# A change to a kernel

A Trainium2 kernel in raw Bass. Each change is traced through the code before it is run; then its result is given, and at the end why.

## The inputs

From the reference program:

~~~python
D_MODEL = 1024
BATCH = 1
SEQ = 512
DEPTH = 1
HEAD_DIM = 64
N_HEADS = 8
N_KV_HEADS = 2
GROUP = N_HEADS // N_KV_HEADS
WINDOW = 128
BLOCK = 128
ATTN_SCALE = HEAD_DIM ** -0.5
ATTN_WIDTH = N_HEADS * HEAD_DIM
KV_WIDTH = N_KV_HEADS * HEAD_DIM
CONV_GROUPS = 8
CONV_WIDTH = CONV_GROUPS * 64
CONV_K = 3
IN_WIDTH = ATTN_WIDTH + 2 * KV_WIDTH + 3 * CONV_WIDTH + 2 * D_MODEL
D_FF = 2816
FFN_CONV_K = 3
NORM_EPS = 1e-5
DEPTH_2 = 2
CHUNK = 64
MIX_WIDTH = D_MODEL
ATT_HEADS = 8
ATT_HEAD_DIM = 64
ATT_WIDTH = ATT_HEADS * ATT_HEAD_DIM
LEFT_CHUNKS = 8
BAND = (LEFT_CHUNKS + 1) * CHUNK
REL_CLIP = 256
RET_HEADS = 4
RET_HEAD_DIM = 128
RET_WIDTH = RET_HEADS * RET_HEAD_DIM
SPLIT_WIDTHS = (ATT_WIDTH, ATT_WIDTH, ATT_WIDTH, ATT_WIDTH,
                RET_WIDTH, RET_WIDTH, RET_WIDTH, RET_WIDTH)
IN_WIDTH_2 = sum(SPLIT_WIDTHS)
EPS = 1e-6
ROPE_BASE = 10000.0
NEG_INF = -1e30
_drawn_inputs = setup_inputs
def setup_inputs(seed=0):
    out = dict(first_inputs(seed))
    for name, value in second_inputs(seed + 1).items():
        if name != "x":
            out[name + "_2"] = value
    return out
def setup_inputs(seed=0):
    import zlib
    import numpy as np
    out = dict(_drawn_inputs(seed))
    spreads = {}
    factors = {'sinks': 7.599, 'ffn_norm': 2.922, 'rel_bias_2': 8.0, 'final_gain_2': 2.867}
    for name, (base, spread) in spreads.items():
        noise = np.random.default_rng([zlib.crc32(name.encode()), seed]).standard_normal(out[name].shape)
        drawn = base * np.exp(spread * noise) if base else spread * noise
        out[name] = __import__('jax').numpy.asarray(drawn.astype(out[name].dtype))
    for name, factor in factors.items():
        out[name] = (out[name] * factor).astype(out[name].dtype)
    return out
~~~

## The kernel

This version passes the check below. Parts that the changes do not touch are left out, as marked.

~~~python
import numpy as np
import concourse.bass as bass
from concourse import mybir
from contextlib import ExitStack
def block_then_hybrid_layers(
    nc, x, mix_norm, w_in, b_in, sinks, conv_w, w_attn_branch, w_conv_branch, w_out, ffn_norm, w_up,
    ffn_conv_w, w_down, final_norm, positions_2, norm_gain_2, w_in_2, w_out_2, rel_rev, final_gain_2,
    const_a, const_d, out,
):
    F32 = mybir.dt.float32
    F32R = mybir.dt.float32r
    I32 = mybir.dt.int32
# ... lines 13 to 17 left out
    class Line(Counter):
# ... lines 19 to 21 left out
        def put(self, ins, after, done, step):
            need = {}
            for tok in flat(after):
                src, val = tok
# ... lines 26 to 30 left out
            self.items.append(([(s.sem, v) for s, v in need.items()], ins, done, step))
            return (done, done.n) if done is not None else None
        def play(self, e):
            for waits, ins, done, step in self.items:
# ... lines 35 to 37 left out
                if done is not None:
                    i.then_inc(done.sem, step)
# ... lines 40 to 48 left out
    with ctx:
        sem = lambda n: ctx.enter_context(nc.semaphore(n))
        PE, DV, AC, PO, SP = (Line(sem("s_" + n)) for n in ("pe", "dve", "act", "pool", "sp"))
# ... lines 52 to 60 left out
        NRAW, NW = 3, 4
        RAW = sb("raw", NRAW * 1024)
        WHI = sb("whi", NW * 1024, F32R)
        WLO = sb("wlo", NW * 1024, F32R)
# ... lines 65 to 88 left out
        XMH, XML, PA, PTA, ZC, ROWS, RX, MASK = pool_plan("a_", [
# ... lines 90 to 92 left out
        _, UB, CB = pool_plan("f_", [("sums", 2048, F32), ("u", 4 * 514, F32), ("c", 4 * 512, F32)])
# ... lines 94 to 97 left out
        SUMS = at("sums", 1024, pool_off)
# ... lines 99 to 102 left out
        RS = at("rs", 512, x1_off + 4 * (4096 + 7 * 512))
# ... lines 104 to 106 left out
        YB = at("yb", 512, pool_off - 4 * 512)
        PS = [ctx.enter_context(nc.psum_tensor(f"ps{i}", [128, 512], F32)) for i in range(8)]
        bank_free = {i: [] for i in range(8)}
        def claim(bank):
            free, bank_free[bank] = bank_free[bank], None
            assert free is not None, bank
            return free
# ... lines 114 to 121 left out
        def f32(ap):
            return ap.bitcast(F32)
        def act(o, i, func=ACT.Copy, scale=1.0, bias=None, accum=None, after=()):
            kw = {"scale": scale}
            if bias is not None:
                kw["bias"] = bias
            if accum is not None:
                kw["accum_out"] = accum
            return AC.put(lambda e: e.activation(o, i, func, **kw), after, AC, 1)
        def tt(o, a, b, op, after=(), on=DV):
            return on.put(lambda e: e.tensor_tensor(o, a, b, op), after, on, 1)
        def stt(o, a, s, b, op0, op1, after=()):
            return DV.put(lambda e: e.scalar_tensor_tensor(o, a, s, b, op0, op1), after, DV, 1)
# ... lines 135 to 138 left out
        def copy(o, a, after=(), on=DV):
            return on.put(lambda e: e.tensor_copy(o, a), after, on, 1)
        def ttr(o, a, b, op0, op1, init, accum, after=()):
            return DV.put(lambda e: e.tensor_tensor_reduce(o, a, b, 1.0, init, op0, op1, accum), after, DV, 1)
        def blocks(o, i, after=()):
            return DV.put(lambda e: e.transpose(o, i), after, DV, 1)
        def add_up(o, i, after=()):
            return DV.put(lambda e: e.tensor_reduce(o, i, mybir.AxisListType.X, ALU.add), after, DV, 1)
        def memset(o, v, after=(), on=PO):
            return on.put(lambda e: e.memset(o, v), after, on, 1)
        def mm(o, l, r, start, stop, after=(), mark=False):
            return PE.put(lambda e: e.matmul(o, l, r, start=start, stop=stop), after, PE if mark else None, 1)
        def tr(o, i, ident, after=(), mark=False):
            return PE.put(lambda e: e.transpose(o, i, ident), after, PE if mark else None, 1)
        def dma(o, i, done, after=()):
# ... lines 154 to 157 left out
        def begin(work):
            n = next(work, None)
            if n is not None:
                later(n, work)
# ... lines 162 to 165 left out
        def hook():
            n_prod[0] += 1
            if n_prod[0] % 8 == 0:
                step()
# ... lines 170 to 172 left out
        def halves_later(hi, lo, src, after, free=()):
# ... lines 174 to 181 left out
            def take(self):
                self.i += 1
                k = self.ids[self.i % len(self.ids)]
                free, self.free[k] = self.free[k], None
                assert free is not None
                return k, self.aps[k], free
# ... lines 188 to 194 left out
        def plan_fm(w, m, k0=0, nk=8, on_pool=False):
            plan.append(([(0, nk, kview(w)[:, k0:k0 + nk, 128 * m:128 * m + 128])], nk, 128, on_pool))
        def plan_tm(w, k0, c0, nk, n):
            plan.append(([(0, nk, kview(w)[:, k0:k0 + nk, c0:c0 + n])], nk, n, False))
        raw_sems = [Counter(sem(f"s_raw{i}")) for i in range(NRAW)]
        class Stream:
# ... lines 201 to 203 left out
            def load(self):
# ... lines 205 to 208 left out
                parts, nk, nc_, _ = plan[i]
                base = 1024 * (i % NRAW)
                for k0, k1, src in parts:
                    dst = RAW[:, base + k0 * nc_:base + k1 * nc_].rearrange("p (k c) -> p k c", c=nc_)
                    self.raw[i] = dma(dst, src, raw_sems[i % NRAW], after=self.lo_read.get(i - NRAW, ()))
            def split(self):
                i = self.n_split
                if i >= len(plan):
                    return
                self.n_split += 1
                parts, nk, nc_, on_pool = plan[i]
                n = nk * nc_
                raw = RAW[:, 1024 * (i % NRAW):1024 * (i % NRAW) + n]
                hi = WHI[:, 1024 * (i % NW):1024 * (i % NW) + n]
                lo = WLO[:, 1024 * (i % NW):1024 * (i % NW) + n]
                free = self.done.get(i - NW, ())
                self.hi[i] = act(hi, raw, after=[self.raw[i], free])
                yield 1
                self.lo[i] = tt(lo, raw, f32(hi), ALU.subtract, after=[self.raw[i], free, self.hi[i]],
                                on=PO if on_pool else DV)
                self.lo_read[i] = self.lo[i]
                self.load()
            def take(self):
                i = self.n_take
                self.n_take += 1
                nk, nc_ = plan[i][1:3]
                b = 1024 * (i % NW)
                v = lambda t: t[:, b:b + nk * nc_].rearrange("p (k c) -> p k c", c=nc_)
                return i, v(WHI), v(WLO)
        W = Stream()
        def product(w, bank, ks, start, stop, last=False, by_k=False):
            i, wh, wl = w
            o = PS[bank][:, :]
            order = [(part, j) for part in range(3) for j in range(len(ks))]
            if by_k:
                order.sort(key=lambda a: a[1])
            for n, (part, j) in enumerate(order):
                kw, x, k = ks[j]
                s, e = start and n == 0, n == len(order) - 1
                l, tl = (wl, W.lo) if part == 2 else (wh, W.hi)
                r, tx = (x.lo, x.tl) if part == 1 else (x.hi, x.th)
                tok = mm(o, l[:, kw, :], r[:, k, :], s, stop and e, after=[tl[i], tx[k], claim(bank) if s else ()],
                         mark=e and (stop or last))
                hook()
            if last:
                W.done[i] = tok
            return tok
        class Feats:
            def __init__(self, hi, lo):
                self.hi = hi[:, :].rearrange("p (k c) -> p k c", c=512)
                self.lo = lo[:, :].rearrange("p (k c) -> p k c", c=512)
# ... lines 260 to 262 left out
        X0, X1, XM = Feats(X0H, X0L), Feats(X1H, X1L), Feats(XMH, XML)
        Hk = lambda k: H[:, 512 * k:512 * k + 512]
        h_tok = {}
        T = Slots([TMP[:, 512 * i:512 * i + 512] for i in range(5)])
        def tiles(a):
            return a.rearrange("p (t c) -> p t c", c=128)
        def rsqrt_of(src, n, scale, eps, after, on=DV, c=None):
            c = cols(3 * n) if c is None else c
            v, y, a = c[:, 0:n], c[:, n:2 * n], c[:, 2 * n:3 * n]
            t = ts(v, src, scale, eps, ALU.mult, ALU.add, after=after, on=on)
            if n == 32:
                t = ts(v[:, 16:32], src[:, 16:32], scale, None, ALU.mult, after=t, on=on)
                t = stt(v[:, 16:32], v[:, 0:16], 1e-6, v[:, 16:32], ALU.mult, ALU.add, after=t)
            t = ts(y.bitcast(I32), v.bitcast(I32), -0.5, 1597463007.0, ALU.mult, ALU.add, after=t, on=on)
            for _ in range(3):
                t = tt(a, y, y, ALU.mult, after=t, on=on)
                if on is DV:
                    t = stt(a, a, -0.5, v, ALU.mult, ALU.mult, after=t)
                    t = stt(y, a, 1.5, y, ALU.add, ALU.mult, after=t)
                else:
                    t = tt(a, a, v, ALU.mult, after=t, on=on)
                    t = ts(a, a, -0.5, 1.5, ALU.mult, ALU.add, after=t, on=on)
                    t = tt(y, a, y, ALU.mult, after=t, on=on)
            return y, t
        diag_free = []
        def make_diag(r, after):
# ... lines 289 to 291 left out
            t = tt(rl, r, rh, ALU.subtract, after=t)
            for i, part in enumerate((rh, rl)):
                d = tiles(DIAG[:, 512 * i:512 * i + 512])
                t = tt(d, IDENT.unsqueeze(1).broadcast_to([128, 4, 128]), part.unsqueeze(2).broadcast_to([128, 4, 128]),
                       ALU.mult, after=[t, diag_free])
            return t
        def spread_rows(dst, tdiag, bank, free=()):
            mm(PS[bank][:, :], ONESR[:, :], DIAG[:, 0:512], True, False, after=[tdiag, t_ones, claim(bank)])
            tp = mm(PS[bank][:, :], ONESR[:, :], DIAG[:, 512:1024], False, True, mark=True)
            diag_free[:] = [tp]
            ta = act(dst, PS[bank][:, :], after=[tp, free])
            bank_free[bank] = [ta]
            return ta
        def token_sums(n, bank):
            turned = blocks(SQ[:, 0:512 * n], SUMS[:, 0:512 * n], after=[sums_tok[i] for i in range(n)])
            part = SUMS[:, 0:16 * n]
            t = add_up(part, SQ[:, 0:512 * n].rearrange("p (j b) -> p j b", b=32), after=turned)
            yield
            o = PS[bank][:, 0:16 * n]
            yield o, mm(o, FOLD[:, :], part, True, True, after=[t, va["fold"], claim(bank)], mark=True)
# ... lines 312 to 339 left out
        for m in range(9):
            if m < 8:
                plan_fm(win, 18 + m)
                plan_fm(win, 26 + m)
            if m:
                c = slice(128 * (m - 1), 128 * m)
                plan.append(([(0, 4, kview(wab)[:, :, c]), (4, 8, kview(wcb)[:, :, c])], 8, 128, False))
        for m in range(8):
            plan_fm(wo, m)
        PARTS = [(0, 6), (6, 14), (14, 22)]
        for a, b in PARTS:
            for j in range(a, b):
                plan_fm(wup, j)
                plan_fm(wup, 22 + j)
            for m in range(8):
# ... lines 355 to 368 stand in the diff
                for m in range(8):
                    plan_fm(wo2, m)
            else:
                for half in range(2):
                    for k0 in range(0, 8, 2):
                        plan_tm(wo2, k0, 512 * half, 2, 512)
        x2 = x[0].rearrange("(t p) c -> p t c", p=128)
        xt = XTM[:, :].rearrange("p (t c) -> p t c", c=1024)
        rows = [ROWS[:, 0:128], ROWS[:, 128:256], ROWS[:, 256:384]]
        t_ones = memset(ONES[:, :], 1.0)
        t_mix = dma(rows[0][0:8, :], mix_norm[0].rearrange("(a b) -> a b", b=128), d_mix)
        t_id = dma(CA[:, 0:128], const_a[:, 0:128], d_id)
        t_x = []
        for c in range(4):
            t_x.append(dma(xt[:, :, 256 * c:256 * c + 256], x2[:, :, 256 * c:256 * c + 256], d_x[c]))
            if c == 0:
                W.load()
        W.load()
# ... lines 387 to 394 left out
        W.load()
# ... lines 396 to 398 left out
        for _ in range(NRAW - 3):
            W.load()
# ... lines 401 to 415 left out
        for _ in range(9):
            mm(PS[7][:, 0:128], ONES[:, :], ONES[:, :], True, True, after=t_ones)
        tv = tr(PS[0][:, 0:8], rows[0][0:8, :], IDENT[0:8, 0:8], after=[t_mix, t_id], mark=True)
        t_mix = copy(COLS[:, 0:8], PS[0][:, 0:8], after=tv)
        bank_free[0] = [t_mix]
        def vectors_to_columns():
            free = claim(7)
            for i, n, c0 in ((1, 82, 8), (2, 128, 90)):
                tv = tr(PS[7][:, c0:c0 + n], rows[i][0:n, :], IDENT[0:n, 0:n], after=[t_rows, t_id, free], mark=True)
            t = copy(COLS[:, 8:218], PS[7][:, 8:218], after=tv)
            bank_free[7] = [t]
# ... lines 427 to 430 left out
        def x_features(k):
            bank = 1 + k % 7
            free = claim(bank)
            for t in range(4):
                tp = tr(PS[bank][:, 128 * t:128 * t + 128], xt[:, t, 128 * k:128 * k + 128], IDENT,
                        after=[t_x[k // 2], t_id, free], mark=t == 3)
            hi, lo = X0.hi[:, k, :], X0.lo[:, k, :]
            X0.th[k] = act(hi, PS[bank][:, :], scale=MIX(k), after=[tp, t_mix])
            X0.tl[k] = stt(lo, PS[bank][:, :], MIX(k), f32(hi), ALU.mult, ALU.subtract, after=[tp, X0.th[k]])
            def rest():
                h_tok[k] = act(Hk(k), PS[bank][:, :], after=[X0.tl[k]])
                bank_free[bank] = [X0.tl[k], h_tok[k]]
            return tp, rest
        rests = {}
        for c in range(4):
            for k in (2 * c, 2 * c + 1):
                t_xtr, rests[k] = x_features(k)
            if c == 0:
                at_once(W.split())
                w0 = W.take()
            if c == 1 or c == 2:
                rests.pop(2 * c - 2)()
            if c >= 2:
                product(w0, 0, X0.ks(2 * c - 4, 2 * c - 2, 2 * c - 4), c == 2, False)
        product(w0, 0, X0.ks(4, 6, 4), False, False)
        tok0 = product(w0, 0, X0.ks(6, 8, 6), False, True, last=True)
        at_once(W.split())
        for k in (4, 6, 7):
            rests.pop(k)()
        at_once(W.split())
        ss = cols(4)
        t_sq = []
        for t in range(4):
            o, s = xt[:, t, :], ss[:, t:t + 1]
            if t % 2:
                t_sq.append(ttr(o, o, o, ALU.mult, ALU.add, 0.0, s, after=[t_xtr]))
            else:
                t_sq.append(act(o, o, ACT.Square, accum=s, after=[t_xtr]))
        t_xdead = [t_xtr, t_sq]
        rb = {}
        class Banks:
            def __init__(self, ids):
                self.ids, self.i = ids, -1
            def next(self):
                self.i += 1
                return self.ids[self.i % len(self.ids)]
        def scaled(bank, tok):
            k, t, free = T.take()
            a = tt(t, PS[bank][:, :], RB[:, :], ALU.mult, after=[tok, rb["rb"], free])
            bank_free[bank] = [a]
            return k, t, a
        def proj(evac):
            bank = banks.next()
            tok = product(W.take(), bank, X0.ks(0, 8), True, True, last=True)
            begin(evac(bank, tok))
            begin(W.split())
        def first_tiles(evacs, between, done=(), wait=0):
            toks = list(done)
            for i, work in enumerate(between):
                if i >= len(done):
                    b = banks.next()
                    toks.append((b, product(W.take(), b, X0.ks(0, 8), True, True, last=True, by_k=not toks)))
                begin(W.split())
                work()
            for (b, t), ev in zip(toks, evacs):
                if wait:
                    later(wait, ev(b, t))
                else:
                    begin(ev(b, t))
# ... lines 500 to 548 left out
        def evac_v(bank, tok):
# ... lines 550 to 559 left out
            src = PS[3][:, :].rearrange("p (b g d) -> p g b d", b=4, g=2)
# ... lines 561 to 580 left out
        def unit_a(g, n):
            c0 = 128 if n == 0 else 0
# ... lines 583 to 596 left out
            _, p_all, pfree = pa.take()
# ... lines 598 to 623 left out
            _, pt, tfree = pta.take()
# ... lines 625 to 662 left out
        def conv_taps(c, z, w, after, free):
            t1 = act(c, z[:, 2:514], scale=w[2], after=[after, free])
            yield 1
            t2 = stt(c, z[:, 1:513], w[1], c, ALU.mult, ALU.add, after=[after, t1])
# ... lines 667 to 707 left out
        banks = Banks([3, 5, 1, 2, 0])
        first_tiles([evac_k, evac_v, evac_q(0)], [norm_a, lambda: None, spread_a], [(0, tok0)])
        banks = Banks([1, 2, 0])
# ... lines 711 to 759 left out
        def evac_gate(j):
            def go(bank, tok):
                k, t, a = scaled(bank, tok)
                yield 1
                kk, th, free = ths.take()
# ... lines 765 to 767 left out
        def merge(m, ba, bc, tok_a, tok_c):
            (ka, tha, t_a), (kc, thc, t_cg) = gates.pop(0), gates.pop(0)
            k1, t1, f1 = T.take()
            k2, t2, f2 = T.take()
# ... lines 772 to 787 left out
        for m in range(9):
# ... lines 789 to 791 left out
            if m == 1:
                banks = Banks([0, 1, 2, 3, 4, 5, 6])
# ... lines 794 to 823 left out
        def out_tiles(nk, late, gain, scales, group):
            ws = [W.take() for _ in range(group)]
            bs = [banks.next() for _ in range(group)]
            for m, (w, b) in enumerate(zip(ws, bs)):
                product(w, b, X1.ks(0, nk - late), True, False, by_k=m == 0)
            for m in range(8):
# ... lines 830 to 832 left out
                else:
                    w, b = W.take(), banks.next()
                    tok = product(w, b, X1.ks(0, nk), True, True, last=True, by_k=m == 0)
                begin(new_h(m, b, tok, gain, scales))
                begin(W.split())
        out_tiles(8, 0, FFN, [None], 0)
        def norm_steps(eps, n=1, wait=1):
            st = {}
            def go():
                sums = token_sums(n, 7)
                next(sums)
                yield wait
                o, tok = next(sums)
                r, t = rsqrt_of(o, 16 * n, 1.0 / 1024, eps, tok, c=NRM[:, 0:48 * n])
                bank_free[7] = [t]
# ... lines 848 to 852 left out
            return st, [lambda: begin(go()), lambda: None]
# ... lines 854 to 858 left out
        def evac_up(f, slot):
            def go(bank, tok):
                ku, u, fu = ub.take()
                a = tt(u[:, 2:514], PS[bank][:, :], RB[:, :], ALU.mult, after=[tok, rb["rb"], fu])
                bank_free[bank] = [a]
# ... lines 864 to 867 left out
                if f < 22:
                    yield 1
                    kt, th, ft = T.take()
                    t1 = act(th, c, ACT.Tanh, scale=0.5, after=[tc, ft])
                    yield 1
                    t2 = stt(c, th, 1.0, c, ALU.add, ALU.mult, after=[t1, tc])
                    T.free[kt] = [t2]
                    ff[f] = (kc, c, t2)
                else:
# ... lines 877 to 879 left out
                    t3 = tt(c, g, c, ALU.mult, after=[tc, tg])
                    cb.free[kg] = [t3]
                    yield 1
                    X1.th[slot], X1.tl[slot] = yield from halves_later(
                        X1.hi[:, slot, :], X1.lo[:, slot, :], c, t3, down_done[0])
                    cb.free[kc] = [X1.th[slot], X1.tl[slot]]
            return go
        for pi, (a, b) in enumerate(PARTS):
            evs = []
            for j in range(a, b):
                evs += [evac_up(j, j - a), evac_up(22 + j, j - a)]
            if pi == 0:
                first_tiles(evs[:2], norm_steps(1e-5)[1])
                evs = evs[2:]
                rot["dec"] = dma(DEC[:, :], const_d, d_dec, after=rot["turns"])
            for ev in evs:
# ... lines 896 to 898 left out
            down_done[0] = [W.done[W.n_take - 1]]
# ... lines 900 to 913 left out
        HT = nc.dram_tensor("h_turned", (1024, 512), F32).ap()
        pd_free, spot_free = [[]], [[], []]
        SPOT = [nc.dram_tensor(f"turned_{i}", (128, 1280), F32).ap() for i in range(2)]
        def layer_b(l):
            nonlocal banks
            tok_k, tok_q, tok_v, tok_s2, bias_of = {}, {}, {}, {}, {}
            X1.th.clear()
            X1.tl.clear()
            slot_free, q_read, v_read = {s: [] for s in range(4, 8)}, {}, {}
            banks = Banks([0, 1, 2])
            def load_bias(i):
                k, o, free = ms.take()
                src = bass.AP(tensor=rel_rev.tensor, offset=rel_rev.offset + (8 * l + i) * 640, ap=[[1, 128], [1, 512]])
                t = dma(o, src, d_m[k], after=free)
                a = ts(o[:, 0:448], o[:, 0:448], -1.0, None, ALU.mult, after=t, on=PO)
                bias_of[i] = k, o, [a, tt(o[:, 448:512], AHEAD, o[:, 448:512], ALU.subtract, after=[t, t_c], on=PO)]
            ms.free[1] = [ms.free[1], W.done[W.n_take - 1]]
# ... lines 931 to 933 left out
            def views(s):
                z = sets[s % 2]
                f = lambda a, n: z[:, a:a + n]
                if s < 4:
                    return {"kh": [f(0, 512), f(512, 512)], "kl": [f(1024, 512), f(1536, 512)],
                            "q": [f(2048, 512), f(2560, 512)]}
                return {"kh": f(0, 512), "kl": f(512, 512), "qh": f(1024, 512), "ql": f(1536, 512)}
            def v_at(j, t):
                if j == 3:
                    z = SETS[:, 0:6144].rearrange("p (s c) -> p s c", c=3072)
                    return z[:, :, 2048 + 256 * t:2304 + 256 * t]
                z = X1H[:, 2048:4096] if j == 1 else SETS[:, 6144:8192]
                return z[:, 512 * t:512 * t + 512].rearrange("p (s c) -> p s c", c=256)
            def ev_k(s):
                def go(bank, tok):
                    k, t, a = scaled(bank, tok)
                    yield 1
                    v = views(s)
                    tok_k[s] = yield from double_k(v["kh"], v["kl"], t, None, a, qk_free[s % 2])
                    T.free[k] = tok_k[s]
                return go
            def ev_q(s):
                def go(bank, tok):
                    k, t, free = T.take()
                    a = stt(backwards(t), tiles(PS[bank][:, :]), -0.125, tiles(RB[:, :]), ALU.mult, ALU.mult,
                            after=[tok, rb["rb"], free])
                    bank_free[bank] = [a]
                    yield 1
                    tok_q[s] = yield from stack_q(views(s)["q"], t, None, a, qk_free[s % 2])
# ... lines 963 to 1008 stand in the diff
                    yield 1
                    k2, th, f2 = T.take()
                    t1 = act(th, t, ACT.Tanh, scale=0.5, after=[a, f2])
                    yield 1
                    k3, s2, f3 = s2s.take()
                    t2 = stt(s2, th, 1.0, t, ALU.add, ALU.mult, after=[a, t1, f3])
                    tok_s2[s] = k3, s2, t2
                    T.free[k], T.free[k2] = [t2], [t2]
                return go
            rc_tok = [None]
            def ev_r(s, hi, lo, store):
                def go(bank, tok):
                    k1, ta, f1 = T.take()
                    k2, tb, f2 = T.take()
                    o = PS[bank]
                    t1 = tt(ta, o[:, :], RC[:, :], ALU.mult, after=[tok, rc_tok[0], f1])
                    t2 = tt(tb[0:64], o[64:128, :], RS[64:128, :], ALU.mult, after=[tok, rc_tok[0], f2])
                    t3 = tt(tb[64:128], o[0:64, :], RS[0:64, :], ALU.mult, after=[tok])
                    bank_free[bank] = [t3]
                    t4 = tt(ta, ta, tb, ALU.add, after=[t1, t3], on=PO)
                    T.free[k2] = [t4]
                    yield 2
                    v = views(s)
                    store[s] = yield from halves_later(v[hi], v[lo], ta, t4, qk_free[s % 2])
                    T.free[k1] = list(store[s])
                return go
            def head(i, rest=1):
# ... lines 1036 to 1038 left out
                def score(t, o, free):
                    qs = v["q"][e][:, 128 * t:128 * t + 128]
                    n = 128 * (t + 1)
                    mm(o, qs, v["kh"][e][:, 0:n], True, False, after=[tok_k[s][e], tok_q[s][e], free])
                    return mm(o, qs, v["kl"][e][:, 0:n], False, True, mark=True)
                outs = {3: PS[3][:, :], 0: PS[4][:, 0:128], 2: PS[4][:, 128:512], 1: PS[6][:, 0:256]}
                tps = {3: score(3, outs[3], claim(3))}
                free = claim(4)
                score(0, outs[0], free)
                tps[0] = tps[2] = score(2, outs[2], free)
                tps[1] = score(1, outs[1], claim(6))
                if e == 1:
                    qk_free[s % 2] = q_read[s] = [tps[1]]
# ... lines 1052 to 1055 left out
                kp, pb, pfree = hps.take()
                p = {t: pb[:, PO_T[t]:PO_T[t] + 128 * (t + 1)] for t in range(4)}
# ... lines 1058 to 1060 left out
                def soft(t, tok):
                    return act(p[t], p[t], ACT.Exp, scale=-1.0, bias=mn[:, t:t + 1], accum=rs[:, t:t + 1], after=tok)
                tm = {t: biased(t, tps[t]) for t in (3, 0, 2, 1)}
                bank_free[3], bank_free[4], bank_free[6] = [tm[3]], [tm[2]], [tm[1]]
                ms.free[km] = [tm[1]]
                if km == 1:
                    slot_free[4].append(tm[1])
# ... lines 1068 to 1074 left out
                t_p = {t: act(p[t], p[t], scale=rd[:, t:t + 1], after=t_rd) for t in range(4)}
# ... lines 1076 to 1078 left out
                for t, k0, k1, x0, x1, dx in ((0, 0, 1, 0, 1, 1), (1, 0, 2, 1, 5, 3), (2, 0, 2, 2, 6, 3), (2, 2, 3, 7, 8, 1),
                                              (3, 0, 2, 3, 7, 3), (3, 2, 4, 8, 10, 1)):
                    tb = blocks(pd[:, x0:x1:dx, :, :], p[t][:, 128 * k0:128 * k1].rearrange("p (k i c) -> p k i c", i=4, c=32),
# ... lines 1082 to 1094 left out
                _, pt, tfree = ptbs.take()
                hi, lo = pt[:, 0:1280], pt[:, 1280:2560]
                th = act(hi, px, after=[t_px, tfree])
                yield 1
                tl = tt(lo, px, f32(hi), ALU.subtract, after=[t_px, th, tfree])
                pxs.free[kx] = [th, tl]
                yield 1
                o, free = PS[7], claim(7)
                by_q = lambda a, x0, x1: a.rearrange("p (q x) -> p q x", q=4)[:, :, 32 * x0:32 * x1]
                for kt in range(4):
                    vk = v_at(s // 2, kt)[:, s % 2, 128 * e:128 * e + 128]
                    x0, x1 = AT_K[kt], AT_K[kt] + 4 - kt
                    mm(by_q(o[:, :], kt, 4), vk, by_q(hi, x0, x1), kt == 0, False, after=[tok_v[s // 2], th, free])
                    tp = mm(by_q(o[:, :], kt, 4), vk, by_q(lo, x0, x1), False, kt == 3, after=tl, mark=kt == 3)
                ptbs.free[0] = [tp]
                if e == 1:
                    v_read[s] = [tp]
                    if s in (2, 3):
                        for free in slot_free.values():
                            free.append(tp)
# ... lines 1115 to 1118 left out
                if e == 0:
                    _, _, yfree = ybs.take()
# ... lines 1121 to 1125 left out
                t2 = tt(y, q4(o[r, :]), q4(t[r, :]), ALU.add, after=[t1, yfree])
                bank_free[7] = [t2]
                T.free[k] = [t2]
                if e == 1:
                    k3, s2, ts2 = tok_s2[s]
                    k, t, free = T.take()
                    t3 = tt(t, YB[:, :], s2, ALU.mult, after=[t2, ts2, free])
                    ybs.free[0] = [t3]
                    s2s.free[k3] = [t3]
                    yield 1
                    X1.th[s], X1.tl[s] = yield from halves_later(X1.hi[:, s, :], X1.lo[:, s, :], t, t3)
                    T.free[k] = [X1.th[s], X1.tl[s]]
            def h_final(k):
                t = tt(Hk(k), Hk(k), RB2[:, :], ALU.mult, after=[rb["rb2"], h_read[k]], on=PO)
                h_tok[k] = ts(Hk(k), Hk(k), FIN(k), None, ALU.mult, after=t, on=PO)
                slot_free[5].append(t)
# ... lines 1142 to 1145 left out
            y_half, rk_tok, rq_tok = {}, {}, {}
            def ret(i):
                s = 4 + i
                v = views(s)
                def score(kt, bank, c0, free):
                    n = 512 - 128 * kt
                    o = PS[bank][:, c0:c0 + n]
                    kk, q = slice(128 * kt, 128 * kt + 128), slice(128 * kt, 512)
                    mm(o, v["kh"][:, kk], v["qh"][:, q], True, False, after=[rk_tok[s], rq_tok[s], free])
                    mm(o, v["kh"][:, kk], v["ql"][:, q], False, False)
                    return o, mm(o, v["kl"][:, kk], v["qh"][:, q], False, True, mark=True)
                def decay(kt, o, tp):
                    a0, n = PT_K[kt], 512 - 128 * kt
                    return tt(pb[:, a0:a0 + n], o, DEC[:, 512 * i:512 * i + n], ALU.mult, after=[tp, rot["dec"], pfree])
                o0, tp0 = score(0, 3, 0, claim(3))
# ... lines 1161 to 1166 stand in the diff
                bank_free[3] = [t0]
# ... lines 1168 to 1187 stand in the diff
                    o = PS[3 + t // 2][:, 256 * (t % 2):256 * (t % 2) + 256]
                    for kt in range(t + 1):
                        c = PT_K[kt] + 128 * (t - kt)
                        mm(o, hi[:, c:c + 128], v_at(s // 2, kt)[:, s % 2, :], kt == 0, False, after=[th, tl, tok_v[s // 2], free[t // 2]])
                        tp = mm(o[:, 0:128], lo[:, c:c + 128], v_at(s // 2, kt)[:, s % 2, 0:128], False, kt == t, mark=kt == t)
                    ends.append(tp)
                ptbs.free[0] = [tp]
                qk_free[s % 2] = [tp]
                yield 1
                part = lambda a: a.rearrange("p (t c) -> p t c", c=256)
                both = [part(PS[3 + h][:, :]) for h in range(2)]
                ob = [tiles(pb[:, 256 * h:256 * h + 256]) for h in range(2)]
                tmp = [tiles(pb[:, 512 + 256 * h:768 + 256 * h]) for h in range(2)]
                t1 = [act(tmp[h], both[h][:, :, 128:256], after=[ends[2 * h + 1], th, tl]) for h in range(2)]
                yield 1
                t2 = [tt(ob[h], both[h][:, :, 0:128], tmp[h], ALU.add, after=[t1[h], tl]) for h in range(2)]
                bank_free[3], bank_free[4] = [t2[0]], [t2[1]]
                yield 1
                sc = cols(4)
# ... lines 1207 to 1213 stand in the diff
                yield 1
                free = claim(7)
                for t in range(4):
                    tp = tr(PS[7][:, 128 * t:128 * t + 128], ob[t // 2][:, t % 2, :], IDENT, after=[t5[t], free], mark=t == 3)
                rps.free[kp] = [tp]
                yield 1
                while s not in tok_s2:
                    yield 1
                k3, s2, ts2 = tok_s2[s]
                k, t, free = T.take()
                t3 = tt(t, PS[7][:, :], s2, ALU.mult, after=[tp, ts2, free])
                bank_free[7] = [t3]
                s2s.free[k3] = [t3]
                yield 1
                X1.th[s], X1.tl[s] = yield from halves_later(X1.hi[:, s, :], X1.lo[:, s, :], t, t3,
                                                             slot_free[s])
                T.free[k] = [X1.th[s], X1.tl[s]]
            def h_turn(k):
                pd = PD[:, 512 * (k % 2):512 * (k % 2) + 512]
                t = blocks(pd.rearrange("p (i t c) -> p i t c", i=4, t=4),
                           Hk(k).rearrange("p (t i c) -> p i t c", t=4, i=4), after=[h_tok[k], pd_free[0], turn_free[k % 2]])
                turn_free[k % 2] = [dma(HT[128 * k:128 * k + 128, :], pd, d_ht[k % 2], after=t)]
                h_read[k].append(t)
                yield
            def h_back(i):
                src = HT.rearrange("(x j) (i c) -> i j x c", x=32, i=4)[i]
                h_back_tok.append(dma(H[32 * i:32 * i + 32, :].rearrange("p (x c) -> p x c", c=128), src, d_hb,
                                      after=[turn_free, [h_read[k] for k in range(8)]]))
# ... lines 1242 to 1257 stand in the diff
                    at_step(49 + 3 * k, h_final(k))
            else:
                for k in range(8):
                    at_step(63 + 2 * k, h_turn(k))
                for i in range(4):
                    at_step(81 + 2 * i, h_back(i))
            n_prod[0] = 0
            banks = Banks([0, 1, 2, 5])
            first_tiles(evs[:2], steps)
            for n, ev in enumerate(evs[2:]):
                if n == 1:
                    banks = Banks([0, 1, 2])
                    a1 = tt(RC[:, :], ROT[:, 0:512], RB[:, :], ALU.mult, after=[rb["rb"], rot["tok"]], on=PO)
                    rc_tok[0] = [a1, tt(RS[:, :], ROT[:, 512:1024], RB[:, :], ALU.mult, after=[rb["rb"]], on=PO)]
                if isinstance(ev, int):
# ... lines 1273 to 1277 left out
        banks = Banks([0, 1, 2, 6])
        out_tiles(8, 1, lambda m: NG2(m), [None], 4)
        tok_s2 = layer_b(1)
        t_gain = dma(GAIN[:, :], bass.AP(tensor=final_gain_2.tensor, offset=final_gain_2.offset,
                                         ap=[[0, 128], [1, 1024]]), d_gain, after=[W.done[W.n_take - 1]])
# ... lines 1283 to 1287 left out
        def out_half(t, bank, tok):
            o = ob[:, t, 0:512]
            a = stt(small(o), small(PS[bank][:, :]), 0.5, hv[:, 0:16, t, :], ALU.mult, ALU.add, after=[tok, h_back_tok])
# ... lines 1291 to 1293 left out
            bank_free[bank] = [a]
            o_tok[t] = b
        def out_mm(bank, t, k, kk, w, start, stop, mark, a=0, b=512):
            i, wh, wl = w
            xh, xl = X1.hi[:, k, 128 * t:128 * t + 128], X1.lo[:, k, 128 * t:128 * t + 128]
            mm(PS[bank][:, 0:b - a], xh, wh[:, kk, a:b], start, False, after=[W.hi[i], X1.th[k], claim(bank) if start else ()])
            hook()
            mm(PS[bank][:, 0:b - a], xh, wl[:, kk, a:b], False, False, after=[W.lo[i]])
            hook()
            tok = mm(PS[bank][:, 0:b - a], xl, wh[:, kk, a:b], False, stop, after=[X1.tl[k]], mark=mark)
            hook()
            return tok
        b0 = [0, 1, 2, 6]
        for kb in range(4):
            w = W.take()
            for kk in range(2):
                k = 2 * kb + kk
                for t in range(4):
                    tok = out_mm(b0[t], t, k, kk, w, k == 0, k == 7, k == 7 or (kk == 1 and t == 3))
                    if k == 7:
                        out_half(t, b0[t], tok)
            W.done[w[0]] = tok
            begin(W.split())
        ws = [W.take() for _ in range(4)]
        def out_part(t, a, b, bank):
            c0, n = 512, b - a
            for k in range(8):
                tok = out_mm(bank, t, k, k % 2, ws[k // 2], k == 0, k == 7, k == 7, a - c0, b - c0)
            o = ob[:, t, a:b]
            x_ = stt(small(o), small(PS[bank][:, 0:n]), 0.5, hv[:, a // 32:b // 32, t, :], ALU.mult, ALU.add, after=tok)
            bank_free[bank] = [x_]
# ... lines 1325 to 1330 left out
        tg = [tt(o, o, GAIN[:, 0:512], ALU.mult, after=[o_tok[3], t_gain], on=PO)]
        for t in range(4):
            parts = [(512, 1024)] if t < 3 else [(512, 768), (768, 1024)]
            sm = cols(1)
            tsm = ts(sm, so[:, t:t + 1], 1.0 / 1024, 1e-6, ALU.mult, ALU.add, after=o_tok[t])
            for i, (a, b) in enumerate(parts):
                sq, y = out_part(t, a, b, (3 + t + i) % 8)
                if b < 1024:
                    s2 = cols(1)
                    tsm = stt(s2, sq, 1.0 / 1024, sm, ALU.mult, ALU.add, after=[tsm, y])
                    sm = s2
                    o = ob[:, t, a:b]
                    tg.append(tt(o, o, GAIN[:, a:b], ALU.mult, after=[y, t_gain]))
            c = cols(3)
            v, r, a = c[:, 0:1], c[:, 1:2], c[:, 2:3]
            tr_ = act(r, sq, ACT.Sqrt, scale=1.0 / 1024, bias=sm, after=[tsm, y])
            tv = stt(v, sq, 1.0 / 1024, sm, ALU.mult, ALU.add, after=[tsm, y])
            tr_ = DV.put(lambda e, r=r: e.reciprocal(r, r), tr_, DV, 1)
            tr_ = tt(a, r, r, ALU.mult, after=tr_)
            tr_ = stt(a, a, -0.5, v, ALU.mult, ALU.mult, after=[tr_, tv])
            tr_ = stt(r, a, 1.5, r, ALU.add, ALU.mult, after=tr_)
            if t < 3:
                for a in (0, 512):
                    o = ob[:, t, a:a + 512]
                    tf = stt(o, o, r, GAIN[:, a:a + 512], ALU.mult, ALU.mult, after=[tr_, t_gain])
                t_done = dma(out[0][128 * t:128 * t + 128, :], ob[:, t, :], d_out, after=tf)
            else:
                tf = act(ob[:, t, 0:512], ob[:, t, 0:512], scale=r, after=[tr_, tg])
                t_done = dma(out[0][128 * t:128 * t + 128, 0:512], ob[:, t, 0:512], d_out, after=tf)
                o = ob[:, t, 512:768]
                tf = ts(o, o, r, None, ALU.mult, after=[tr_, tg])
                o = ob[:, t, 768:1024]
                tf = stt(o, o, r, GAIN[:, 768:1024], ALU.mult, ALU.mult, after=[tr_, t_gain])
                t_done = dma(out[0][128 * t:128 * t + 128, 512:1024], ob[:, t, 512:1024], d_out, after=tf)
        assert W.n_take == len(plan) and not agenda
        with nc.Block() as block:
            @block.sync
            def _(e):
# ... lines 1369 to 1371 left out
            def _(e):
                AC.play(e)
            @block.vector
            def _(e):
                DV.play(e)
            @block.gpsimd
            def _(e):
                PO.play(e)
            @block.tensor
            def _(e):
# ... lines 1382 to 1400 left out
def kernel(**inputs):
# ... lines 1402 to 1405 left out
    def give(name, a):
        arrays[f"in_{name}_dram"] = a
        args.append(nc.dram_tensor(f"in_{name}_dram", a.shape, mybir.dt.from_np(a.dtype), kind="ExternalInput").ap())
# ... lines 1409 to 1417 left out
    args.append(nc.dram_tensor("out_0_dram", (1, 512, 1024), mybir.dt.float32, kind="ExternalOutput").ap())
# ... lines 1419 to 1421 left out
~~~

## The check

Each version is built for the chip and then run in the instruction-level simulator with its race detector on. The run must end, and the outputs must be finite and agree with the reference within bounds. A version can fail by a data race, a semaphore race, a deadlock, NaN or inf, wrong values, a read of memory that it has not written, or a refusal by the build. The simulator fills memory that was never written with NaN and refuses most reads of bytes that still belong to an earlier tile.

## Change 1, to the kernel above

~~~diff
--- before.py
+++ after.py
@@ -355,14 +355,14 @@
                 plan_fm(wdn, m, a, b - a)
         for l in range(2):
             wi2, wo2 = w_in_2[l], w_out_2[l]
-            order = [4, 0, "v", 12, 5, 1, 13, 6, 2, "v", 14, 7, 3, 15]
-            order += [20, 16, "v", 21, 17, "v", 22, 18, 28, 23, 19, 29, 30, 31]
-            v_cols = iter([1024, 1280, 3072, 3328])
+            order = [4, 0, 5, "v", 1, 12, 6, 2, 13, 7, 3, 14, 15]
+            order += [20, 16, 21, "v", 17, 22, 18, 28, 23, 19, 29, 30, 31]
+            v_cols = iter([1024, 3072])
             for m in order:
                 if m == "v":
                     c0 = next(v_cols)
-                    plan_tm(wi2, 0, c0, 4, 256)
-                    plan_tm(wi2, 4, c0, 4, 256)
+                    for k0 in range(0, 8, 2):
+                        plan_tm(wi2, k0, c0, 2, 512)
                 else:
                     plan_fm(wi2, m)
             if l == 0:
@@ -963,46 +963,44 @@
                     T.free[k] = tok_q[s]
                 return go
             def project_v(j):
-                ws, bs = [W.take() for _ in range(2)], [banks.next() for _ in range(2)]
-                free = [[], (), [v_read.get(s) for s in (0, 1)], [q_read.get(s) for s in (2, 3)]][j]
+                bs = [banks.next(), banks.next(), 5 + j, banks.next()]
+                frees = [[], []] if j == 0 else [[v_read[s] for s in (0, 1)], [q_read[s] for s in (2, 3)]]
                 r, tr_ = st["r"]
-                def evac(bank, ts_, tok):
-                    n, parts = 64 if j < 2 else 128, []
-                    for t in ts_:
-                        src, v = PS[bank][:, 256 * (t % 2):256 * (t % 2) + 256], v_at(j, t)
-                        if j < 2:
+                n = 64 + 64 * j
+                def evac(t, tok):
+                    bank, parts = bs[t], []
+                    for half in range(2):
+                        v = v_at(2 * j + half, t)
+                        if j == 0:
                             v = v.rearrange("p s (e c) -> p (s e) c", c=128)
-                        parts.append((v[:, :, 0:n], v[:, :, n:2 * n], src.rearrange("p (h c) -> p h c", c=n), r[:, t:t + 1]))
-                    for hi, _, src, rt in parts:
-                        th = act(hi, src, scale=rt, after=[tok, tr_, free])
+                        src = PS[bank][:, 256 * half:256 * half + 256].rearrange("p (h c) -> p h c", c=n)
+                        parts.append((half, v[:, :, 0:n], v[:, :, n:2 * n], src))
+                    th = [act(hi, src, scale=r[:, t:t + 1], after=[tok, tr_, frees[half]]) for half, hi, _, src in parts]
                     yield 1
-                    for hi, lo, src, rt in parts:
-                        tl = stt(lo, src, rt, f32(hi), ALU.mult, ALU.subtract, after=[tok, tr_, th, free])
+                    tl = [stt(lo, src, r[:, t:t + 1], f32(hi), ALU.mult, ALU.subtract, after=[tok, tr_, th[half], frees[half]])
+                          for half, hi, lo, src in parts]
                     bank_free[bank] = [th, tl]
-                    tok_v.setdefault(j, []).extend([th, tl])
-                n = 0
-                for t in range(4):
-                    b = bs[t // 2]
-                    o = PS[b][:, 256 * (t % 2):256 * (t % 2) + 256]
-                    for part in range(3):
-                        for k in range(8):
-                            i, wh, wl = ws[k // 4]
-                            x, tx = (X0.lo, X0.tl) if part == 1 else (X0.hi, X0.th)
-                            w, tw = (wl, W.lo) if part == 2 else (wh, W.hi)
-                            first, end = (part, k) == (0, 0), (part, k) == (2, 7)
-                            tok = mm(o, x[:, k, 128 * t:128 * t + 128], w[:, k % 4, :], first, end,
-                                     after=[tx[k], tw[i], claim(b) if first and t % 2 == 0 else ()],
-                                     mark=end or (part, k) == (2, 3))
-                            if (part, k, t) == (2, 3, 3):
-                                W.done[ws[0][0]] = tok
-                            n += 1
-                            if n % 2 == 0:
-                                hook()
-                    if t % 2:
-                        begin(evac(b, (t - 1, t), tok))
-                W.done[ws[1][0]] = tok
-                begin(W.split())
-                begin(W.split())
+                    for half in range(2):
+                        tok_v.setdefault(2 * j + half, []).extend([th[half], tl[half]])
+                for kb in range(4):
+                    i, wh, wl = W.take()
+                    for t in range(4):
+                        for kk in range(2):
+                            k = 2 * kb + kk
+                            xh, xl = (x[:, k, 128 * t:128 * t + 128] for x in (X0.hi, X0.lo))
+                            first, end = k == 0, k == 7
+                            mm(PS[bs[t]][:, :], xh, wh[:, kk, :], first, False,
+                               after=[X0.th[k], W.hi[i], claim(bs[t]) if first else ()])
+                            hook()
+                            mm(PS[bs[t]][:, :], xh, wl[:, kk, :], False, False, after=[W.lo[i]])
+                            hook()
+                            tok = mm(PS[bs[t]][:, :], xl, wh[:, kk, :], False, end, after=[X0.tl[k]],
+                                     mark=end or (kk == 1 and t == 3))
+                            hook()
+                        if kb == 3:
+                            begin(evac(t, tok))
+                    W.done[i] = tok
+                    begin(W.split())
             def ev_g(s):
                 def go(bank, tok):
                     k, t, a = scaled(bank, tok)
@@ -1161,6 +1159,7 @@
                 free = claim(4)
                 o1, _ = score(1, 4, 0, free)
                 o3, tp3 = score(3, 4, 384, free)
+                o2, tp2 = score(2, 5, 0, claim(5))
                 yield 1
                 kp, pb, pfree = rps.take()
                 t0 = decay(0, o0, tp0)
@@ -1168,20 +1167,16 @@
                 t1 = decay(1, o1, tp3)
                 t3 = decay(3, o3, tp3)
                 bank_free[4] = [t3]
-                o2, tp2 = score(2, 5, 0, claim(5))
+                t2 = decay(2, o2, tp2)
+                bank_free[5] = [t2]
                 yield 1
                 _, pt, tfree = ptbs.take()
                 hi, lo = pt[:, 0:1280], pt[:, 1280:2560]
-                t2 = decay(2, o2, tp2)
-                bank_free[5] = [t2]
-                th = [act(hi[:, 0:512], pb[:, 0:512], after=[t0, tfree]),
-                      act(hi[:, 512:1024], pb[:, 512:1024], after=[t3, tfree])]
-                yield 1
-                th.append(act(hi[:, 1024:1280], pb[:, 1024:1280], after=[t2, tfree]))
+                cuts = ((0, 512), (512, 1280))
+                th = [act(hi[:, a:b], pb[:, a:b], after=[(t0, t2)[j], tfree]) for j, (a, b) in enumerate(cuts)]
+                yield 1
                 tl = [tt(lo[:, a:b], pb[:, a:b], f32(hi[:, a:b]), ALU.subtract, after=[th[j], tfree])
-                      for j, (a, b) in enumerate(((0, 512), (512, 1024)))]
-                yield 1
-                tl.append(tt(lo[:, 1024:1280], pb[:, 1024:1280], f32(hi[:, 1024:1280]), ALU.subtract, after=[th[2], tfree]))
+                      for j, (a, b) in enumerate(cuts)]
                 yield 1
                 ends, free = [], [claim(3), claim(4)]
                 for t in range(4):
@@ -1207,7 +1202,7 @@
                 for t in range(4):
                     t3 = act(tmp[t // 2][:, t % 2, :], ob[t // 2][:, t % 2, :], ACT.Square, accum=sc[:, t:t + 1],
                              after=t2[t // 2])
-                rr, t4 = rsqrt_of(sc, 4, 1.0 / 128, 1e-6, t3, on=PO)
+                rr, t4 = rsqrt_of(sc, 4, 1.0 / 128, 1e-6, t3)
                 yield 3
                 t5 = [act(ob[t // 2][:, t % 2, :], ob[t // 2][:, t % 2, :], scale=rr[:, t:t + 1], after=t4)
                       for t in range(4)]
@@ -1242,16 +1237,16 @@
                 yield
             start = step_no[0]
             at_step = lambda n, work: agenda.setdefault(start + n, []).append(work)
-            at_step(13 - l, head(0, 1))
-            for i in range(1, 8):
-                at_step(13 - l + 6 * i if i == 0 else 12 + 6 * i, head(i))
-            evs = []
-            for s in range(4):
-                evs += [ev_k(s), ev_q(s)] + [s // 2] * (s % 2 == 0) + [ev_g(s)]
-            for s in range(4, 8):
-                evs += [ev_r(s, "kh", "kl", rk_tok), ev_r(s, "qh", "ql", rq_tok)]
-                evs += [[2], [3], [ev_g(4)], [ev_g(5), ev_g(6), ev_g(7)]][s - 4]
-            for i, n in enumerate((66, 74, 82, 91)):
+            for i, n in enumerate((13 - l, 20, 27, 32, 37, 42, 48, 54)):
+                at_step(n, head(i))
+            att = [(ev_k, 0), (ev_q, 0), (ev_k, 1), 0, (ev_q, 1), (ev_g, 0), (ev_k, 2), (ev_q, 2), (ev_g, 1), (ev_k, 3), (ev_q, 3),
+                   (ev_g, 2), (ev_g, 3)]
+            rk = lambda s: ev_r(s, "kh", "kl", rk_tok)
+            rq = lambda s: ev_r(s, "qh", "ql", rq_tok)
+            att += [(rk, 4), (rq, 4), (rk, 5), 1, (rq, 5), (rk, 6), (rq, 6), (ev_g, 4), (rk, 7), (rq, 7), (ev_g, 5), (ev_g, 6),
+                    (ev_g, 7)]
+            evs = [e if isinstance(e, int) else e[0](e[1]) for e in att]
+            for i, n in enumerate((66, 76, 84, 92)):
                 at_step(n - 1, a_step_later(ret(i)))
             if l == 0:
                 for k in range(8):
~~~

### Trace

1. Hunks in order.
 - Plan: the `order` lists change; `v_cols` becomes 1024 and 3072; V weights arrive as four pieces of 2 k-tiles × 512 columns.
 - `project_v`: takes four banks `[next, next, 5 + j, next]`, fills both v halves per call, and evacuates per token tile.
 - `ret` scores: score(2) on bank 5 moves before the first yield.
 - `ret` decay and split: decay(2) moves up, the cuts become (0,512),(512,1280), and one yield disappears.
 - `rsqrt_of` moves from Pool to Vector.
 - Agenda: head starts are 13-l,20,27,32,37,42,48,54; ret starts are 66,76,84,92; `evs` is rebuilt.

2. Does the plan match the consumers? First list: 4,0,5,v,1,12,6,2,13,7,3,14,15. `att` gives k0,q0,k1,V0,q1,g0,k2,q2,g1,k3,q3,g2,g3, with k=4+s, q=s, g=12+s. They agree item by item. Second list: 20,16,21,v,17,22,18,28,23,19,29,30,31 against rk4,rq4,rk5,V1,rq5,rk6,rq6,g4,rk7,rq7,g5,g6,g7, also equal. Four takes per V meet four `plan_tm` entries, and 2·512 = 1024 fills one weight slot exactly.

3. Weight slots: each kb takes one, marks its last matmul by `mark=end or (kk == 1 and t == 3)`, sets `W.done[i] = tok`, and then begins one split. Take, done, split is the rhythm `proj` has, so `done.get(i - NW)` finds its entry. At kb=0, t=3, kk=1 the token is marked; at kb=3 `end` marks it. No None token is stored.

4. Banks for V0: `first_tiles` uses 0 and 1 of `[0, 1, 2, 5]` if `steps` has two entries (its line is left out); k1 takes 2; at n==1 the list resets and V0 gets 0,1,5,2. All are distinct, and `scaled` hands banks back at once. The next `proj` claims bank 0. evac(0) began 18 hooks earlier, which holds two multiples of 8, so its `bank_free[bank] = [th, tl]` has run.

5. Shapes: j=0 has n=64; `src` is [128,4,64] and v rearranges to [128,4,128], cut at 64. j=1 has n=128; `src` is [128,2,128] and v is [128,2,256]. The PSUM output is 512 fp32, one full bank, which the Trainium skill's PSUM page permits. Accumulation starts once per bank at k=0 and covers the whole width, so no second start clears a partial group.

6. Storage of V: half 1 of V0 goes to X1H columns 2048:4096 with an empty free list. Its evacuation waits on a V matmul that follows all earlier reads of X1 on PE; the TensorE page says matmuls complete in program order. Half 0 of V1 overwrites `SETS[:, 6144:8192]`, guarded by v_read of 0 and 1 (heads 1 and 3, started at 20 and 32). Half 1 overwrites the q regions, guarded by q_read of 2 and 3. Are those keys present when `frees` is built?

7. Hook count: a product has 24 hooks = 3 steps, and `project_v` has 4·4·2·3 = 96 = 12 steps. V0 runs 9–21. Then come nine products (to 48), then rk4, rq4, rk5 (to 57). V1 runs 57–69. Head 7 scores at 54, so `q_read[3]` exists at 57. Bank 6 for V1 is claimed just after 58; head 7 returns it after its bias stage, and some of those lines are left out.

8. Inputs of `ret`: rq4 ends at 54 and its halves come by about 57, before 66. rq5 ends at 72 and is stored about 75, before 76. rq7 ends at 87 and is stored about 90, before 92. Bank 5 is claimed at 66 and returned at 67; V1 sits on 6, so the earlier score(2) does not meet it.

9. When does ret(0) read V? Scores at 66; first yield to 67 (decays); second to 68 (`ptbs.take`, th); third to 69 (tl); fourth to 70, where the matmuls carry `after=[th, tl, tok_v[s // 2], free[t // 2]]` with s//2 = 2. The removed yield had put this at 71, and the old V for that index ended at 60.

10. When is `tok_v[2]` complete? evac(2) begins after hook 90 of V1 and resumes at 69. evac(3) begins after hook 96, whose step 69 has already run inside `hook()`; its `yield 1` targets step 70. Only after that yield does `tok_v.setdefault(2 * j + half, []).extend(...)` run. So evac(3) and ret(0) share step 70. Which comes first?

11. ret(0) was requeued while step 69 was running; evac(3) was appended after step 69 returned. If `step` advances the counter and then runs that list in append order, ret(0) goes first, and `tok_v[2]` holds only the tokens of tiles 0, 1 and 2. The body of `step` is left out; were the counter advanced after the list, evac(3) would be queued first and the list would be complete.

12. Under the first reading, t=3, kt=3 reads `v_at(2, 3)`, both the hi and lo parts. No other wait covers them: ret's th precedes evac(3)'s acts on the Activation queue, and ret's tl was put on Vector at 69, before evac(3)'s stt. The V1 matmuls precede on PE, but that orders nothing about the evacuation. The read is then unordered against both writers, and the bytes hold V0's old data.

13. Heads: head 0 starts at 13 (12 in layer 1) and needs V0's last tokens, set at 22. The yields up to its V product are partly left out, so this margin cannot be settled. Head 1 needs `tok_s2[0]`, set about 29 after g0 ends at 27; again the count is partly hidden.

14. The split cuts: th[1] covers 512:1280 and waits only t2. In DV program order t2 follows t1 and t3, all waited through the same Vector counter, so t2's value implies theirs. `rsqrt_of` on Vector uses chained tokens and legal SBUF operands.

15. Weighing: plan, shapes, banks and overwrite guards close. What remains is the tie at step 70, where ret(0) probably snapshots a token list lacking the last V tile. With the usual counter-first step this is an unordered SBUF read against Activation and Vector writes, present in both layers. The forecast is a data race, with real uncertainty resting on the unseen `step`.

Verdict before the run: it fails with a data race (chance of passing: 46 in 100).

### Result

The version failed with a data race.

~~~text
PsumBankConflict: PSUM bank conflict (core 0): DVE READ(ps0) and the earlier Activation READ(ps0) both use PSUM bank 0, partitions 0-31, and nothing orders them: the earlier instruction is Activation instruction #431 and engine DVE is only synchronized with Activation instructions through #430.
Prior Instruction I-1680 : ACT Activation out=[dt.float32r@x1h_55_set+2048:[[4096, 128], [128, 4], [1, 64]]] in=[dt.float32@ps0_set+256:[[512, 128], [1, 256]], 0, dt.float32@stat_63_set+24:[[272, 128], [1, 1]], 0] func=ActivationFunctionType.Copy  update:S[s_act]++1
Current Instruction I-4122 : DVE TensorScalarPtr wait:S[s_act]>=430 out=[dt.float32r@b_sets_79_set+6208:[[8192, 128], [128, 4], [1, 64]]] in=[dt.float32@ps0_set:[[512, 128], [1, 256]], dt.float32@stat_63_set+24:[[272, 128], [1, 1]], dt.float32@b_sets_79_set+6144:[[8192, 128], [128, 4], [1, 64]]] op0=AluOpType.mult reverse0=False op1=AluOpType.subtract reverse1=False apply_transpose=False is_tensor_scalar_addr=False is_scalar_tensor_tensor=True is_tensor_tensor_scan=False negate_second_output=False  update:S[s_dve]++1
~~~

## Trying a fix

The message names two engines reading bank 0 unordered. Activation #431 reads `ps0` from column 256 into `x1h` column 2048: `evac` of tile 0, `half` 1. The Vector read of `ps0` from column 0, writing `b_sets` column 6208, is `half` 0's `stt`; it waits for `s_act` at 430, half 0's `act`. The new `th[half]` therefore leaves the other half's `act` reading the same bank; disjoint columns do not help. Each `stt` must wait for both entries of `th`.

A separate slip, trace steps 9 to 12: `ret(0)` likely reads `tok_v[2]` at step 70 before `evac(3)` extends it. Each list must hold eight tokens, two per tile, before its matmuls are emitted. `head` takes `tok_v` likewise, with a margin partly hidden, so both readers get that guard.

~~~diff
--- before.py
+++ after.py
@@ -978,5 +978,5 @@
                     th = [act(hi, src, scale=r[:, t:t + 1], after=[tok, tr_, frees[half]]) for half, hi, _, src in parts]
                     yield 1
-                    tl = [stt(lo, src, r[:, t:t + 1], f32(hi), ALU.mult, ALU.subtract, after=[tok, tr_, th[half], frees[half]])
+                    tl = [stt(lo, src, r[:, t:t + 1], f32(hi), ALU.mult, ALU.subtract, after=[tok, tr_, th, frees[half]])
                           for half, hi, lo, src in parts]
                     bank_free[bank] = [th, tl]
@@ -1098,4 +1098,6 @@
                 pxs.free[kx] = [th, tl]
                 yield 1
+                while len(tok_v.get(s // 2, ())) < 8:
+                    yield 1
                 o, free = PS[7], claim(7)
                 by_q = lambda a, x0, x1: a.rearrange("p (q x) -> p q x", q=4)[:, :, 32 * x0:32 * x1]
@@ -1179,4 +1181,6 @@
                       for j, (a, b) in enumerate(cuts)]
                 yield 1
+                while len(tok_v.get(s // 2, ())) < 8:
+                    yield 1
                 ends, free = [], [claim(3), claim(4)]
                 for t in range(4):
~~~

Waiting for all of `th` puts both Activation reads of a bank before either Vector read, and Activation never waits for those Vector reads, so no cycle arises. The guards emit nothing and vanish when eight tokens exist; otherwise `ret(0)` likely moves from step 70 to 71, where the earlier version had it. A shifted step could meet a slot or bank still held, and left-out stages of `head` may hide another fault. Passing is more likely than not. Chance of passing: 77 in 100.

The patched version passed the check.

The run passed with the wait on `th` and the two guards together. By the code only the wait orders the two reads of bank 0, which cures the bank conflict; the two guards were not run alone and rest on left-out lines (not run on a chip). It gives up half 0's `stt` beside half 1's `act`. "The new `th[half]` therefore leaves the other half's `act` reading the same bank" holds for half 0's `stt` only: half 1's already waited for both, through one counter. "Activation never waits for those Vector reads": after `bank_free[bank] = [th, tl]` later ones do, through PE; being later, they close no cycle.

## Why change 1 failed

The deciding rule is in the Trainium skill's PSUM page: two engines may not touch one bank and quadrant unordered, reads included. In the passing kernel `th` was one name overwritten in the loop, so every `stt` waited for the last `act`, and one Activation counter made that cover the earlier ones.

A chip is exposed too: the page measured ScalarE-read with VectorE-read collisions raising `PSUM_COLLISION`, with colliding readers mostly getting wrong data, and `th[1]` follows `th[0]` directly. This kernel on a chip: not run.

The trace in hindsight. The outcome was reached by a wrong cause: steps 10 to 12 blamed the tie of `evac(3)` and `ret(0)`, while the run stopped at an earlier bank conflict. Step 15 is false in "Plan, shapes, banks and overwrite guards close". Step 4 is false in "which holds two multiples of 8": hooks 79 to 96 hold 80, 88 and 96, three. Steps 4 and 5 checked claims and widths, not the waits between the two readers of a bank. Steps 10 to 12 rest on the left-out `step`, steps 7 and 13 on left-out lines. With a counter-first `step` the tie is a second fault; no run showed it. The patched version holds `ret` back until `tok_v` has eight tokens, so it lacks that fault under either reading.

To carry over. When an evacuation is split into per-half instructions on two engines, check that every access of one engine to a PSUM bank is ordered, in either direction, with every access of the other to that bank in the same quadrant, not only with the one to its own half.
